# A change to a kernel

A Trainium2 kernel in raw Bass. Each change is traced through the code before it is run; then its result is given, and at the end why.

## The inputs

From the reference program:

~~~python
D_MODEL = 1024
BATCH = 1
SEQ = 256
DEPTH = 2
DEC_BATCH = 8
DEC_SEQ = 4
PAST_LEN = 1024
PAGE_SIZE = 128
N_MIXERS = 2
N_CHUNK_LAYERS = (DEPTH + 1) // 2
N_ATTN_LAYERS = DEPTH // 2
CHUNK = 128
CHUNK_WIDTH = D_MODEL
CHUNK_GROUPS = 4
CHUNK_GROUP_DIM = CHUNK_WIDTH // CHUNK_GROUPS
HEAD_DIM = 128
N_HEADS = D_MODEL // HEAD_DIM
N_KV_HEADS = N_HEADS // 2
KV_GROUP = N_HEADS // N_KV_HEADS
ROT_DIM = HEAD_DIM // 4
ROPE_THETA = 500000.0
MOBA_BLOCK = 256
MOBA_TOP_K = 3
Q_BLOCK = 8
N_EXPERT_GROUPS = 4
EXPERTS_PER_GROUP = 4
N_EXPERTS = N_EXPERT_GROUPS * EXPERTS_PER_GROUP
TOP_K_IN_GROUP = 2
D_EXPERT = D_MODEL // 4
NORM_EPS = 1e-6
NEG_INF = -1e30
kernel_name = 'hybrid_chunkmlp_moba_hmoe_step'
~~~

The reference program's inputs, by name, type and shape:

~~~text
x_prompt: float32 [1, 256, 1024]
x_sample: float32 [8, 4, 1024]
cache_k: float32 [1, 80, 128, 4, 128]
cache_v: float32 [1, 80, 128, 4, 128]
page_table: int32 [8, 8]
norm1: float32 [2, 1024]
norm2: float32 [2, 1024]
a_w_in: float32 [1, 1024, 2048]
a_g_v: float32 [1, 1024]
a_w_s: float32 [1, 4, 128, 128]
a_b_s: float32 [1, 4, 128]
a_w_out: float32 [1, 1024, 1024]
b_w_qkv: float32 [1, 1024, 2048]
b_q_norm: float32 [1, 128]
b_k_norm: float32 [1, 128]
b_w_o: float32 [1, 1024, 1024]
moe_w_group: float32 [2, 1024, 4]
moe_b_group: float32 [2, 4]
moe_w_router: float32 [2, 1024, 16]
moe_b_router: float32 [2, 16]
moe_w_gate: float32 [2, 16, 1024, 256]
moe_w_up: float32 [2, 16, 1024, 256]
moe_w_down: float32 [2, 16, 256, 1024]
~~~

## The kernel

This version passes the check below. Parts that the changes do not touch are left out, as marked.

~~~python
from contextlib import ExitStack
import concourse.bass as bass
# ... lines 3 to 8 stand in the diff
P = 128
EPS = 1e-6
NEG = -1e30
KV = 4
G = 2
NH = KV * G
ROT = 32
THETA = 500000.0
# ... lines 17 to 27 stand in the diff
class Chain:
    def __init__(self, eng, sem, base=0):
        self.eng, self.sem, self.base, self.n = eng, sem, base, 0
    def link(self, ins):
        self.n += 1
        ins.then_inc(self.sem, 1)
        self.eng.wait_ge(self.sem, self.base + self.n)
def hybrid_step(nc, t, o):
    D = t["x_prompt"].shape[2]
    TP = t["x_prompt"].shape[1]
    NB, TS = t["x_sample"].shape[0:2]
    TSA = NB * TS
    T = TP + TSA
    DEPTH = t["norm1"].shape[0]
    KT = D // P
    CH = TP // P
    NT = CH + 1
    NPAGE = t["page_table"].shape[1]
    NPOOL = t["cache_k"].shape[1]
    ROWK = KV * P
    NE = t["moe_w_gate"].shape[1]
    EF = t["moe_w_gate"].shape[3]
    FB = EF // P
    SCALE = float(P) ** -0.5
    NG = NB // GRP
    QC = NH * TS
    BLK = NPAGE * P // MOBA_BLOCK
    EP = 4
    R5 = EP + NE
    NR = NT * R5 // EP
# ... lines 58 to 60 left out
    tok = [(c * P, P) for c in range(CH)] + [(TP, TSA)]
    cols, NCONST = const_columns(T, TSA, TS)
    with ExitStack() as ctx:
        def sb(name, shape, dt=F32):
            return ctx.enter_context(nc.sbuf_tensor(name, shape, dt))
        def sem(name):
            return ctx.enter_context(nc.semaphore(name))
        PS = ctx.enter_context(nc.psum_tensor("PS", [P, 8, 512], F32))
        half_a = sb("half_a", [P, KT * D])
        half_b = sb("half_b", [P, KT * D])
        w_a = half_a[:, :].rearrange("p (k n) -> p k n", k=KT)
# ... lines 72 to 79 stand in the diff
        zT = sb("zT", [P, 2 * KT, T])
        tokbuf = sb("tokbuf", [P, NT, D])
        sq = sb("sq", [P, KT, T])
        cst = sb("cst", [P, NCONST])
        ones = sb("ones", [P, P])
# ... lines 85 to 98 left out
        lg = sb("lg", [P, NR, EP])
# ... lines 100 to 103 left out
        ex = sb("ex", [P, NR, EP])
        wsel = sb("wsel", [P, NR, EP])
        s_all = sb("s_all", [P, NR])
# ... lines 107 to 114 stand in the diff
        SnT = sb("SnT", [TSA, P])
        PnT = sb("PnT", [TSA, P])
        Sn = sb("Sn", [P, TSA])
        Pn = sb("Pn", [P, TSA])
# ... lines 119 to 124 left out
        cprod = shared[0:ROT, 0:2 * T].rearrange("p (s n) -> p s n", s=2)
        sprod = shared[0:ROT, 2 * T:4 * T].rearrange("p (s n) -> p s n", s=2)
# ... lines 127 to 134 stand in the diff
        ident = cst[:, cols["ident"]]
        keep_upper = cst[:, cols["keep_upper"]]
        causal_neg = cst[:, cols["causal_neg"]]
        cosT = cst[0:ROT, cols["cos"]]
        sinT = cst[0:ROT, cols["sin"]]
        rotate = cst[0:ROT, cols["rotate"]]
        own_causal = cst[0:TSA, cols["own_causal"]]
        own_neg = cst[:, cols["own_neg"]]
# ... lines 143 to 165 stand in the diff
                eng.wait_ge(S["xt_sb"], k + 1)
            elif n == 1:
                eng.wait_ge(S["z_sb"], k + 1)
# ... lines 169 to 175 stand in the diff
        NU = len(units)
        block = ctx.enter_context(nc.Block())
        @block.sync
        def _(sp):
            def load(dst, src, s):
                sp.dma_start(dst, src).then_inc(s, 16)
            def hold(s, value):
                sp.wait_ge(s, value)
                sp.sem_inc(S["held"], 1)
# ... lines 185 to 200 left out
            for l in range(DEPTH):
                load(w_route[:, l, :, 0:EP], t["moe_w_group"][l].rearrange("(k p) n -> p k n", p=P), S["small_in"])
                load(w_route[:, l, :, EP:R5], t["moe_w_router"][l].rearrange("(k p) n -> p k n", p=P), S["small_in"])
                load(b_route[:, l, 0:EP], t["moe_b_group"][l:l + 1, :], S["small_in"])
# ... lines 205 to 219 stand in the diff
            load(w_a, t["a_w_out"][0].rearrange("(k p) n -> p k n", p=P), S["w_out_in"])
            w_qkv = t["b_w_qkv"][0].rearrange("(k p) n -> p k n", p=P)
            sp.wait_ge(S["z"], 2 * KT)
            load(w_b, w_qkv[:, :, 0:D], S["w_q_in"])
            sp.wait_ge(S["vtok_sb"], 2 * NT)
            sp.dma_start(o["chunk"].rearrange("l b t d -> (l b t) d"), tokbuf[0:TSA, CH, :]).then_inc(S["chunk_out"], 16)
            sp.wait_ge(S["proj"], KT)
# ... lines 227 to 234 stand in the diff
                sp.dma_start(o[rows].rearrange("l a (c p) h d -> p (l a c) (h d)", p=P), src[:, 0:CH, :]).then_inc(S["rows_out"], 16)
            for rows, src in (("ks", ktok), ("vs", vrow)):
                sp.dma_start(o[rows].rearrange("l b t h d -> (l b t) (h d)"), src[0:TSA, CH, :]).then_inc(S["rows_out"], 16)
            sp.wait_ge(S["pages_in"], 16)
            sp.wait_ge(S["qkv"], 2 * KT)
# ... lines 240 to 245 left out
            with sp.Fori(0, NG) as g:
# ... lines 247 to 249 left out
                for bb in range(GRP):
                    hold(S["pv"], 1 + g * GRP + (bb - 1 if bb >= 2 else 0))
                    sequence(g * GRP + bb, v_pages[:, bb % 2], cv, s_v[bb % 2])
# ... lines 253 to 260 stand in the diff
            sp.wait_ge(S["chunk_out"], 16)
        @block.gpsimd
# ... lines 263 to 272 stand in the diff
                    pool.wait_ge(S["roped"], h - 1)
                pool.tensor_tensor(cprod[:, h % 2, :], zT[0:ROT, h, :], cosT, ALU.mult).then_inc(S["rcos"], 1)
# ... lines 275 to 280 stand in the diff
                for k in range(KT):
                    source_ready(act, n, k)
                    act.activation(sq[:, k, :], NORMS[n][0][:, k, :], ACT.Square).then_inc(S["squared"], 1)
            def root(n):
                act.wait_ge(S["meansq"], n + 1)
                act.activation(std[:, 0, :], PS[:, 7, 0:T], ACT.Sqrt, bias=eps[:, :]).then_inc(S["rooted"], 1)
# ... lines 287 to 299 stand in the diff
            for j in range(2 * KT):
                act.wait_ge(S["z"], j + 1)
                act.activation(zT[:, (j + KT) % (2 * KT), :], PS[:, j % 4, 0:T], ACT.Gelu_apprx_tanh).then_inc(S["z_sb"], 1)
                if j == KT - 1:
                    squares(1)
                if j == KT + 1:
# ... lines 306 to 311 stand in the diff
            root(3)
            for i in range(LH + 1):
                if i < LH:
# ... lines 315 to 317 left out
                    act.activation(sq[:, i % KT, :], zT[:, i, :], ACT.Square).then_inc(S["hsq"], 1)
# ... lines 319 to 325 left out
            for i in range(2 * NT):
                _, n = tok[i % NT]
# ... lines 328 to 344 left out
            with act.Fori(0, NG) as g:
# ... lines 346 to 350 left out
                for k in range(BLK):
                    w = slice(k * MOBA_BLOCK, (k + 1) * MOBA_BLOCK)
                    scores = PS[:, 6:8, :].rearrange("p a n -> p (a n)")
                    act.activation(Pd[:, w], scores[:, w], ACT.Exp, bias=dst[:, 16 + k:17 + k], scale=SCALE,
                                   accum_out=dst[:, 24 + k:25 + k]).then_inc(S["dexp"], 1)
                act.activation(Pn[:, :], Sn[:, :], ACT.Exp, bias=dst[:, 15:16], scale=SCALE,
                               accum_out=dst[:, 28:29]).then_inc(S["dexp"], 1)
                act.wait_ge(S["dpt"], g + 1)
# ... lines 359 to 371 stand in the diff
            def norm(n):
                src, col, dest = NORMS[n]
# ... lines 374 to 395 left out
            def route(l):
                link = chain.link
# ... lines 398 to 414 left out
                all5 = s_all[:, :].rearrange("p (c r) -> p c r", c=NT)
                rank5 = rank[:, :, :].rearrange("p (c r) n -> p c r n", c=NT)
                wsel5 = wsel[:, :, :].rearrange("p (c r) n -> p c r n", c=NT)
# ... lines 418 to 445 stand in the diff
                                PS[:, 2 + bb % 2, 0:NPAGE * QC].rearrange("p (j c) -> p j c", j=NPAGE)).then_inc(S["st_sb"], 1)
            dve.wait_ge(S["prep"], 1)
            dve.tensor_copy(gains[:, :], PS[:, 6, 0:5 * KT + 2]).then_inc(S["prep_sb"], 1)
            for k in range(KT):
                dve.wait_ge(S["xt"], k + 1)
                dve.tensor_copy(xT[:, k, :], PS[:, k % 4, 0:T]).then_inc(S["xt_sb"], 1)
# ... lines 452 to 462 left out
            for i in range(2 * NT):
                _, n = tok[i // 2]
# ... lines 465 to 467 left out
            for j in range(KT):
                dve.wait_ge(S["mixed"], j + 1)
                dve.tensor_tensor(uT[:, j, :], PS[:, j % 4, 0:T], uT[:, j, :], ALU.mult).then_inc(S["gated"], 1)
            project(0)
            dve.wait_ge(S["res"], KT)
# ... lines 473 to 479 stand in the diff
                    dve.wait_ge(S["qkv"], i + 1)
                    dve.tensor_copy(zT[:, i, :], PS[:, i % 4, 0:T]).then_inc(S["qkv_sb"], 1)
                h = i - 2
                if 0 <= h < LH:
                    col = 5 * KT + h // NH
# ... lines 485 to 515 left out
            with dve.Fori(0, NG) as g:
# ... lines 517 to 520 left out
                    dve.tensor_copy(kts[:, 0, :], PS[:, 0, :]).then_inc(S["kt_dve"], 1)
# ... lines 522 to 550 left out
                dve.tensor_copy(PnT[:, :], PS[0:TSA, 4, 0:P]).then_inc(S["dpt_dve"], 1)
                dve.wait_ge(S["pv"], 1 + (g + 1) * GRP)
                dve.tensor_copy(hT[:, :, bass.ds(TP + g * TG, TG)].rearrange("p h (b t) -> p h b t", b=GRP),
                                PS[:, 5, 0:P].rearrange("p (b h t) -> p h b t", b=GRP, h=NH)).then_inc(S["pv_sb"], 1)
            project(KT)
            dve.wait_ge(S["res"], 2 * KT)
# ... lines 557 to 562 stand in the diff
                for k in range(KT):
                    pe.wait_ge(S["squared"], n * KT + k + 1)
                    mm = pe.matmul(PS[:, 7, 0:T], mean_d[:, :], sq[:, k, :], start=(k == 0), stop=(k == KT - 1))
                mm.then_inc(S["meansq"], 1)
            def tiles(bank, w, col, src, s, ready=None):
                for k in range(KT):
                    if ready is not None:
                        pe.wait_ge(*ready(k))
                    mm = pe.matmul(PS[:, bank, 0:T], w[:, k, col:col + P], src[:, k, :], start=(k == 0), stop=(k == KT - 1))
# ... lines 572 to 577 left out
            def route(l):
                pe.wait_ge(S["normed"], ((2, 4)[l] + 1) * KT)
                for c, (at, n) in enumerate(tok):
                    out = PS[0:n, 6, c * R5:(c + 1) * R5]
                    pe.matmul(out, ones[0:1, 0:n], b_route[:, l, :], start=True, stop=False)
# ... lines 583 to 617 stand in the diff
                if k >= 4:
                    pe.wait_ge(S["xt_sb"], k - 3)
                for c, (at, n) in enumerate(tok):
                    mm = pe.transpose(PS[:, k % 4, at:at + n], tokbuf[0:n, c, k * P:(k + 1) * P], ident[0:n, 0:n])
                mm.then_inc(S["xt"], 1)
# ... lines 623 to 625 left out
            for j in range(4):
                mm = pe.transpose(PS[:, 5, j * P:(j + 1) * P], ws_in[:, j, :], ident)
# ... lines 628 to 643 left out
            for i in range(2 * NT):
                at, n = tok[i // 2]
                if i >= 2:
                    pe.wait_ge(S["vtok_sb"], i - 1)
                for j in range(4):
                    mm = pe.transpose(PS[0:n, 4 + i % 2, j * P:(j + 1) * P], vT[:, (i % 2) * 4 + j, at:at + n], ident)
# ... lines 650 to 652 left out
            for j in range(KT):
# ... lines 654 to 657 left out
                for c, (at, n) in enumerate(tok):
                    w = wsT[:, q, :] if c < CH else wsS[:, q, :]
                    mm = pe.matmul(PS[:, j % 4, at:at + n], tokbuf[0:n, c, j * P:(j + 1) * P], w,
                                   start=False, stop=True, skip_group_check=True)
                mm.then_inc(S["mixed"], 1)
            pe.wait_ge(S["w_out_in"], 16)
# ... lines 664 to 671 stand in the diff
                if i == KT:
                    pe.wait_ge(S["w_kv_in"], 16)
# ... lines 674 to 691 left out
            for i in range(2 * NT):
                at, n = tok[i % NT]
# ... lines 694 to 728 left out
            with pe.Fori(0, NG) as g:
# ... lines 730 to 760 left out
                for j in range(NPAGE):
                    mm = pe.transpose(PS[:, 6 + j // 4, (j % 4) * P:(j % 4 + 1) * P], ST[:, j, :], ident)
# ... lines 763 to 770 left out
                for bb in range(GRP):
                    pe.wait_ge(s_v[bb % 2], 16 * NPAGE * (2 * g + bb // 2 + 1))
                    for a in range(KV):
                        at = bb * QC + a * G * TS
# ... lines 775 to 778 left out
                        mm = pe.matmul(out, vrow[0:TSA, CH, a * P:(a + 1) * P], PnT[:, at:at + G * TS], start=False, stop=True)
                    mm.then_inc(S["pv"], 1)
            pe.wait_ge(S["pv_sb"], 1 + NG)
            pe.wait_ge(S["w_o_in"], 16)
# ... lines 783 to 798 stand in the diff
def constants(TP, NB, TS, past):
    import numpy as np
    TSA = NB * TS
    T = TP + TSA
    cols, n = const_columns(T, TSA, TS)
    c = np.zeros((P, n), np.float32)
    row, col = np.arange(P)[:, None], np.arange(P)[None, :]
# ... lines 806 to 808 left out
    half = ROT // 2
# ... lines 810 to 812 left out
    c[0:ROT, cols["cos"]] = np.tile(np.cos(ang), (2, 1))
    c[0:ROT, cols["sin"]] = np.tile(np.sin(ang), (2, 1))
# ... lines 815 to 822 left out
    for g in range(NB // GRP):
        b, s = GRP * g + row // (NH * TS), row % TS
        masks.append(np.where((q // TS == b) & (q % TS <= s), 0.0, NEG))
    c[:, cols["own_neg"]] = np.concatenate(masks, 1)
    j, i = np.arange(16) // 4, np.arange(16) % 4
# ... lines 828 to 833 stand in the diff
    import concourse.bacc as bacc
# ... lines 835 to 839 left out
    _, TP, D = inputs["x_prompt"].shape
    NB, TS, _ = inputs["x_sample"].shape
# ... lines 842 to 852 left out
~~~

## The check

Each version is built for the chip and then run in the instruction-level simulator with its race detector on. The run must end, and the outputs must be finite and agree with the reference within bounds. A version can fail by a data race, a semaphore race, a deadlock, NaN or inf, wrong values, a read of memory that it has not written, or a refusal by the build. The simulator fills memory that was never written with NaN and refuses most reads of bytes that still belong to an earlier tile.

## Change 1, to the kernel above

~~~diff
--- before.py
+++ after.py
@@ -3,6 +3,7 @@
 from concourse import mybir
 F32 = mybir.dt.float32
 I32 = mybir.dt.int32
+BF16 = mybir.dt.bfloat16
 ALU = mybir.AluOpType
 ACT = mybir.ActivationFunctionType
 AX = mybir.AxisListType
@@ -17,11 +18,15 @@
 TOP_BLOCKS = 3
 MOBA_BLOCK = 256
 GRP = 4
+SLOT = 64
+HALF = 512
 def const_columns(T, TSA, TS):
     at, out = 0, {}
     for name, n in (("ident", P), ("keep_upper", P), ("causal_neg", P), ("cos", T), ("sin", T),
                     ("rotate", ROT), ("own_causal", TSA), ("own_neg", TSA * TSA // (GRP * TS)),
-                    ("earlier", 16), ("later", 16), ("spread", TSA)):
+                    ("earlier", 16), ("later", 16), ("spread", TSA), ("before", P), ("limits", 4),
+                    ("expert_tri", 256), ("expert_slot", 16), ("extra_slot", 16), ("extra_items", 10),
+                    ("evens", 5), ("first_items", 16), ("lanes", 2 * P), ("halves", 2), ("marks", 18)):
         out[name] = slice(at, at + n)
         at += n
     return out, at
@@ -72,8 +77,7 @@
         w_b = half_b[:, :].rearrange("p (k n) -> p k n", k=KT)
         k_pages = half_a[:, :].rearrange("p (s j n) -> p s j n", s=2, j=NPAGE)
         v_pages = half_b[:, :].rearrange("p (s j n) -> p s j n", s=2, j=NPAGE)
-        ew_gate = [sb(f"ew_gate{u}", [P, KT, EF]) for u in range(2)]
-        ew_up = [sb(f"ew_up{u}", [P, KT, EF]) for u in range(2)]
+        ew_in = [sb(f"ew_in{u}", [P, KT, 2, EF]) for u in range(2)]
         ew_down = [sb(f"ew_down{u}", [P, FB, D]) for u in range(2)]
         xT = sb("xT", [P, KT, T])
         hT = sb("hT", [P, KT, T])
@@ -107,8 +111,35 @@
         s_two = sb("s_two", [P, NR])
         fac = sb("fac", [P, NT, EP])
         gates = sb("gates", [P, NT, NE])
-        gatesT = sb("gatesT", [NE, T])
-        gsel = sb("gsel", [NE, 2, T])
+        group_on = sb("group_on", [P, NT, EP])
+        chosen = sb("chosen", [P, NT, 2, NE])
+        chosen_any = sb("chosen_any", [P, NT, NE])
+        pick = sb("pick", [P, NT, 2, NE])
+        place = sb("place", [P, NT, NE])
+        past_slot = sb("past_slot", [P, NT, NE])
+        over = sb("over", [P, NE, 4])
+        extra = sb("extra", [P, NE])
+        tri = sb("tri", [P, NE * NE])
+        extra_at = sb("extra_at", [P, NE])
+        extra_off = sb("extra_off", [P, NE])
+        slots = sb("slots", [P, NT, 2])
+        gate2 = sb("gate2", [P, NT, 2])
+        gate_rest = sb("gate_rest", [P, NT, 2])
+        marks = sb("marks", [P, NT, 2, 6], BF16)
+        lanes = sb("lanes", [P, 2 * P], BF16)
+        late = tri[0:1, 0:10 * NE].rearrange("p (i e) -> p i e", i=10)
+        late_n = sb("late_n", [1, 10])
+        pairs_f = sb("pairs_f", [1, 8])
+        items = sb("items", [1, NE + 10], I32)
+        pairs = sb("pairs", [1, 1], I32)
+        table = sb("table", [P, 2, 6])
+        tok_off = sb("tok_off", [P, 4])
+        row_idx = sb("row_idx", [P, 2], I32)
+        next_out = sb("next_out", [P, 2], I32)
+        next_gate = sb("next_gate", [P, 2])
+        out_idx = [sb(f"out_idx{u}", [P, 1], I32) for u in range(2)]
+        in_idx = [sb(f"in_idx{u}", [P, 1], I32) for u in range(2)]
+        slot_gate = sb("slot_gate", [P, 2])
         qs = sb("qs", [P, NB * QC])
         stat = sb("stat", [P, 4, 2 * NH])
         dst = sb("dst", [P, 64])
@@ -127,8 +158,18 @@
         sq_flat = sq[:, :, :].rearrange("p k n -> p (k n)")
         ST = sq_flat[:, 0:NPAGE * P].rearrange("p (j c) -> p j c", j=NPAGE)
         Pd = sq_flat[:, NPAGE * P:2 * NPAGE * P]
-        silu = zT[:, 0:FB, :]
-        hid = zT[:, FB:2 * FB, :]
+        z_flat = zT[:, :, :].rearrange("p k n -> p (k n)")
+        x_slots = z_flat[:, 0:1024].rearrange("p (u n) -> p u n", u=2)
+        x_slotsT = z_flat[:, 1024:2048].rearrange("p (u j h n) -> p u j h n", u=2, j=4, h=2)
+        y_slots = z_flat[:, 2048:3072].rearrange("p (u n) -> p u n", u=2)
+        silu = z_flat[0:SLOT, 3072:3072 + EF]
+        hid = z_flat[0:SLOT, 3328:3328 + EF]
+        hidT = z_flat[:, 3584:3584 + FB * SLOT].rearrange("p (f n) -> p f n", f=FB)
+        hot = z_flat[:, 3712:3712 + 6 * P].bitcast(BF16).rearrange("p (c k n) -> p c k n", c=NT, k=2)
+        y_second = z_flat[:, 0:NT * D].rearrange("p (c n) -> p c n", c=NT)
+        x_rows = half_b[:, 0:NT * D].rearrange("p (c n) -> p c n", c=NT)
+        h_dram = nc.dram_tensor("h_rows", [T, D], F32, kind="Internal").ap()
+        y_dram = [nc.dram_tensor(f"y_rows{l}", [T, 2, D], F32, kind="Internal").ap() for l in range(DEPTH)]
         ktok = tokbuf[:, :, 0:ROWK]
         vrow = tokbuf[:, :, ROWK:2 * ROWK]
         uT, vT = zT[:, 0:KT, :], zT[:, KT:2 * KT, :]
@@ -143,23 +184,30 @@
         earlier = cst[:, cols["earlier"]]
         later = cst[:, cols["later"]]
         spread = cst[0:TS, cols["spread"]]
+        before = cst[:, cols["before"]]
+        limits = cst[:, cols["limits"]]
+        expert_tri = cst[:, cols["expert_tri"]]
+        expert_slot = cst[:, cols["expert_slot"]]
+        extra_slot = cst[:, cols["extra_slot"]]
+        halves = cst[:, cols["halves"]]
         names = """x_in const_in small_in pages_in w_v_in w_u_in w_out_in w_q_in w_kv_in w_o_in
             fill prep prep_sb xt xt_sb squared meansq rooted recip normed
             z z_sb vtok vtok_sb mixed gated proj res chunk_out
-            logits shifted exped routed gT gT_sb gsel_sb gb gu silued upped hid_sb down added dve_step
+            logits shifted exped picked counted sent hrows hrows_sb h_out yback_in ysum yt added dve_step
+            xrows xrows_sb hrows_t
             qkv qkv_sb hsq hms hroot hrec hnormed rot rcos rsin roped kvt kvt_sb rows_out gathered
             ps pneg pexp pnorm pt pt_sb po po_sb
             kt kt_dve kt_act sc st_sb sn sn_sb snr S_up dstep dbias dexp dnorm dpt dpt_act dpt_dve pv pv_sb
-            y y_sb y_out held""".split()
+            y_sum y_out held pe_held pool_held y_sum_pool""".split()
         S = {n: sem("s_" + n) for n in names}
-        FROM_ONE = "upped hid_sb added kt sc kt_dve kt_act st_sb pv pv_sb".split()
-        s_eg = [sem(f"s_eg{u}") for u in range(2)]
-        s_eu = [sem(f"s_eu{u}") for u in range(2)]
-        s_ed = [sem(f"s_ed{u}") for u in range(2)]
+        FROM_ONE = "kt sc kt_dve kt_act st_sb pv pv_sb".split()
+        E = [{n: sem(f"e{l}_{n}") for n in """step slid planned xt xt_sb gu silued hid ht ht_sb dn y_sb hot tab idx out
+              in0 in1 w0 w1 wd0 wd1 sc0 sc1""".split()} for l in range(DEPTH)]
+        AHEAD = {"xt_sb": 2, "hid": 2, "ht_sb": 2, "y_sb": 2}
         s_k = [sem(f"s_k{u}") for u in range(2)]
         s_v = [sem(f"s_v{u}") for u in range(2)]
         NORMS = [(xT, 0, hT), (vT, 4 * KT, vT), (xT, 2 * KT, hT), (xT, KT, hT), (xT, 3 * KT, hT)]
-        ADDS = KT * NE
+        ISTEPS = 4
         DSTEPS = 12
         def source_ready(eng, n, k):
             if n == 0:
@@ -169,7 +217,7 @@
             elif n == 2:
                 eng.wait_ge(S["res"], k + 1)
             elif n == 3:
-                eng.wait_ge(S["added"], 1 + ADDS - KT + k + 1)
+                eng.wait_ge(S["added"], k + 1)
             else:
                 eng.wait_ge(S["res"], KT + k + 1)
         units = [(h, c) for h in range(NH) for c in range(CH)]
@@ -205,15 +253,27 @@
                 load(b_route[:, l, EP:R5], t["moe_b_router"][l:l + 1, :], S["small_in"])
             load(pages[:, :], t["page_table"].rearrange("b (a n) -> a (b n)", a=1), S["pages_in"])
             def expert(l, e, u):
-                for dst, name, s in ((ew_gate, "moe_w_gate", s_eg), (ew_up, "moe_w_up", s_eu), (ew_down, "moe_w_down", s_ed)):
-                    load(dst[u][:, :, :], t[name][l, bass.ds(e, 1)].rearrange("a (k p) n -> p (a k) n", p=P), s[u])
+                for f, name in enumerate(("moe_w_gate", "moe_w_up")):
+                    load(ew_in[u][:, :, f, :], t[name][l, bass.ds(e, 1)].rearrange("a (k p) n -> p (a k) n", p=P), E[l][f"w{u}"])
+                load(ew_down[u][:, :, :], t["moe_w_down"][l, bass.ds(e, 1)].rearrange("a (k p) n -> p (a k) n", p=P), E[l][f"wd{u}"])
             def experts(l):
-                with sp.Fori(0, NE // 2 - 1) as i:
+                sp.wait_ge(S["hrows_sb"], 2 * NT * (l + 1))
+                sp.dma_start(h_dram[0:TP, :].rearrange("(c p) d -> p c d", p=P), tokbuf[:, 0:CH, :]).then_inc(S["h_out"], 16)
+                sp.dma_start(h_dram[TP:T, :], tokbuf[0:TSA, CH, :]).then_inc(S["h_out"], 16)
+                sp.wait_ge(E[l]["planned"], 1)
+                n = sp.value_load(pairs[0:1, 0:1], min_val=NE // 2, max_val=NE // 2 + 5)
+                with sp.Fori(0, n - 1) as i:
                     for u in range(2):
-                        done = l * NE + 2 * i + u + 1
-                        hold(S["gu"], FB * done)
-                        hold(S["down"], KT * done)
-                        expert(l, 2 * i + 2 + u, u)
+                        e = sp.value_load(items[0:1, bass.ds(2 * i + 2 + u, 1)], min_val=0, max_val=NE - 1)
+                        hold(E[l]["dn"], 2 * i + u + 1)
+                        expert(l, e, u)
+                for u in range(2):
+                    hold(E[l][f"sc{u}"], 16 * n)
+                    hold(E[l][f"in{u}"], 16 * n + 16)
+                hold(E[l]["xt_sb"], AHEAD["xt_sb"] + 2 * n + 1)
+                for k, dst in enumerate((tokbuf, y_second)):
+                    load(dst[:, 0:CH, :], y_dram[l][0:TP, k, :].rearrange("(c p) d -> p c d", p=P), S["yback_in"])
+                    load(dst[0:TSA, CH, :], y_dram[l][TP:T, k, :], S["yback_in"])
             for u in range(2):
                 expert(0, u, u)
             sp.wait_ge(S["z"], KT)
@@ -227,8 +287,6 @@
             load(w_a, w_qkv[:, :, D:2 * D], S["w_kv_in"])
             experts(0)
             for u in range(2):
-                sp.wait_ge(S["gu"], FB * (NE - 1 + u))
-                sp.wait_ge(S["down"], KT * (NE - 1 + u))
                 expert(1, u, u)
             sp.wait_ge(S["kvt_sb"], 2 * NT)
             for rows, src in (("kp", ktok), ("vp", vrow)):
@@ -253,8 +311,10 @@
             sp.wait_ge(S["kt"], 1 + NB * NPAGE)
             load(w_a, t["b_w_o"][0].rearrange("(k p) n -> p k n", p=P), S["w_o_in"])
             experts(1)
-            sp.wait_ge(S["y_sb"], 2 * NT)
+            sp.wait_ge(S["y_sum"], 1)
+            sp.wait_ge(S["y_sum_pool"], 1)
             sp.dma_start(o["yp"].rearrange("a (c p) d -> p (a c) d", p=P), tokbuf[:, 0:CH, :]).then_inc(S["y_out"], 16)
+            sp.wait_ge(S["y_sum"], 2)
             sp.dma_start(o["ys"].rearrange("b t d -> (b t) d"), tokbuf[0:TSA, CH, :]).then_inc(S["y_out"], 16)
             sp.wait_ge(S["y_out"], 32)
             sp.wait_ge(S["rows_out"], 64)
@@ -263,10 +323,47 @@
         def _(pool):
             for n in FROM_ONE:
                 pool.sem_inc(S[n], 1)
+            for l in range(DEPTH):
+                for n, ahead in AHEAD.items():
+                    pool.sem_inc(E[l][n], ahead)
             for tile, value in ((ones, 1.0), (mean_d, 1.0 / D), (mean_h, 1.0 / P), (eps, EPS)):
                 pool.memset(tile[:, :], value).then_inc(S["fill"], 1)
-            pool.memset(lg[:, :, :], 0.0).then_inc(S["fill"], 1)
+            for tile in (lg, place, past_slot):
+                pool.memset(tile[:, :, :], 0.0).then_inc(S["fill"], 1)
             pool.wait_ge(S["const_in"], 16)
+            pool.tensor_copy(lanes[:, :], cst[:, cols["lanes"]]).then_inc(S["fill"], 1)
+            pool.tensor_copy(marks[:, :, :, 0:3], cst[:, cols["marks"]].rearrange("p (c k n) -> p c k n", c=NT, k=2)).then_inc(S["fill"], 1)
+            pool.tensor_copy(items[:, 0:NE], cst[0:1, cols["first_items"]]).then_inc(S["fill"], 1)
+            def experts(l):
+                def hold(s, value):
+                    pool.wait_ge(s, value)
+                    pool.sem_inc(S["pool_held"], 1)
+                def gather(u):
+                    pool.indirect_dma_start(out=x_slots[:, u, :], out_offset=None, in_=h_dram.rearrange("t (h n) -> (t h) n", h=2),
+                                            in_offset=bass.IndirectOffsetOnAxis(ap=in_idx[u][:, 0:1], axis=0),
+                                            bounds_check=2 * T - 1, oob_is_err=False).then_inc(E[l][f"in{u}"], 16)
+                pool.wait_ge(S["h_out"], 32 * (l + 1))
+                pool.wait_ge(E[l]["planned"], 1)
+                n = pool.value_load(pairs[0:1, 0:1], min_val=NE // 2, max_val=NE // 2 + 5)
+                pool.wait_ge(E[l]["idx"], 1)
+                for u in range(2):
+                    gather(u)
+                with pool.Fori(0, n) as i:
+                    hold(E[l]["idx"], i + 2)
+                    for u in range(2):
+                        hold(E[l]["xt"], 2 * i + u + 1)
+                        gather(u)
+                    for u in range(2):
+                        hold(E[l]["y_sb"], AHEAD["y_sb"] + 2 * i + u + 1)
+                        pool.indirect_dma_start(out=y_dram[l].rearrange("t k (h n) -> (t k h) n", h=2),
+                                                out_offset=bass.IndirectOffsetOnAxis(ap=out_idx[u][:, 0:1], axis=0),
+                                                in_=y_slots[:, u, :], in_offset=None,
+                                                bounds_check=4 * T - 1, oob_is_err=False).then_inc(E[l][f"sc{u}"], 16)
+                for u in range(2):
+                    pool.wait_ge(E[l][f"in{u}"], 16 * n + 16)
+                    pool.wait_ge(E[l][f"sc{u}"], 16 * n)
+                pool.sem_inc(S["pool_held"], 1)
+            experts(0)
             for h in range(LH):
                 pool.wait_ge(S["hnormed"], h + 1)
                 if h >= 2:
@@ -275,6 +372,12 @@
             pool.wait_ge(S["roped"], NH)
             pool.tensor_copy(qs[:, :].rearrange("p (b h t) -> p b h t", b=NB, h=NH),
                              zT[:, 0:NH, TP:T].rearrange("p h (b t) -> p b h t", b=NB)).then_inc(S["gathered"], 1)
+            experts(1)
+            pool.wait_ge(S["yback_in"], 2 * 4 * 16)
+            pool.wait_ge(S["xrows_sb"], 2 * NT)
+            pool.tensor_tensor(tokbuf[:, 1, :], tokbuf[:, 1, :], y_second[:, 1, :], ALU.add).then_inc(S["ysum"], 1)
+            pool.wait_ge(S["ysum"], 1)
+            pool.tensor_tensor(tokbuf[:, 1, :], tokbuf[:, 1, :], x_rows[:, 1, :], ALU.add).then_inc(S["y_sum_pool"], 1)
         @block.scalar
         def _(act):
             def squares(n):
@@ -287,13 +390,21 @@
             def route(l):
                 act.wait_ge(S["shifted"], l + 1)
                 act.activation(ex[:, :, :], ex[:, :, :], ACT.Exp).then_inc(S["exped"], 1)
+            def rows(src_sem, base, dst, done):
+                for i in range(2 * NT):
+                    _, n = tok[i // 2]
+                    act.wait_ge(S[src_sem], base + i + 1)
+                    act.copy(dst[0:n, i // 2, (i % 2) * HALF:(i % 2 + 1) * HALF], PS[0:n, i % 4, :]).then_inc(S[done], 1)
             def experts(l):
-                with act.Fori(0, NE // 2) as i:
+                act.wait_ge(E[l]["planned"], 1)
+                n = act.value_load(pairs[0:1, 0:1], min_val=NE // 2, max_val=NE // 2 + 5)
+                with act.Fori(0, n) as i:
                     for u in range(2):
-                        e = l * NE + 2 * i + u
-                        for f in range(FB):
-                            act.wait_ge(S["gu"], e * FB + f + 1)
-                            act.activation(silu[:, f, :], PS[:, 2 * f, 0:T], ACT.Silu).then_inc(S["silued"], 1)
+                        act.wait_ge(E[l]["gu"], 2 * i + u + 1)
+                        act.activation(silu, PS[0:SLOT, 2 + u, 0:EF], ACT.Silu).then_inc(E[l]["silued"], 1)
+                        act.wait_ge(E[l]["dn"], 2 * i + u + 1)
+                        act.wait_ge(E[l][f"sc{u}"], 16 * i)
+                        act.copy(y_slots[:, u, :], PS[:, 5 + u, :]).then_inc(E[l]["y_sb"], 1)
             act.wait_ge(S["fill"], 5)
             squares(0)
             root(0)
@@ -306,6 +417,8 @@
                     root(1)
             squares(2)
             root(2)
+            act.wait_ge(S["chunk_out"], 16)
+            rows("hrows", 0, tokbuf, "hrows_sb")
             route(0)
             experts(0)
             squares(3)
@@ -359,13 +472,11 @@
                 act.copy(PdT[:, 0:4, :].rearrange("p j c -> p (j c)"), PS[:, 0, :]).then_inc(S["dpt_act"], 1)
             squares(4)
             root(4)
+            act.wait_ge(S["rows_out"], 64)
+            rows("hrows", 2 * NT, tokbuf, "hrows_sb")
             route(1)
+            rows("xrows", 0, x_rows, "xrows_sb")
             experts(1)
-            act.wait_ge(S["rows_out"], 64)
-            for i in range(2 * NT):
-                _, n = tok[i // 2]
-                act.wait_ge(S["y"], i + 1)
-                act.copy(tokbuf[0:n, i // 2, (i % 2) * 512:(i % 2 + 1) * 512], PS[0:n, i % 4, :]).then_inc(S["y_sb"], 1)
         @block.vector
         def _(dve):
             chain = Chain(dve, S["dve_step"])
@@ -418,28 +529,108 @@
                 link(dve.scalar_tensor_tensor(out=fac[:, :, :], in0=rank5[:, :, 0, :], scalar=1.0, in1=two5[:, :, 1:5],
                                               op0=ALU.is_lt, op1=ALU.mult))
                 link(dve.tensor_tensor(fac[:, :, :], fac[:, :, :], all5[:, :, 0:1].to_broadcast([P, NT, EP]), ALU.mult))
-                dve.tensor_tensor(gates[:, :, :].rearrange("p c (r n) -> p c r n", n=EP), wsel5[:, :, 1:5, :],
-                                  fac[:, :, :].unsqueeze(3).to_broadcast([P, NT, EP, EP]), ALU.mult).then_inc(S["routed"], 1)
-                dve.wait_ge(S["gT"], l + 1)
-                dve.tensor_copy(gatesT[:, :], PS[0:NE, 7, 0:T]).then_inc(S["gT_sb"], 1)
-                dve.wait_ge(S["gT_sb"], l + 1)
+                four = [P, NT, EP, EP]
+                link(dve.tensor_tensor(gates[:, :, :].rearrange("p c (r n) -> p c r n", n=EP), wsel5[:, :, 1:5, :],
+                                       fac[:, :, :].unsqueeze(3).to_broadcast(four), ALU.mult))
+                link(dve.tensor_scalar(group_on[:, :, :], rank5[:, :, 0, :], 1.0, None, ALU.is_lt))
+                for k in range(2):
+                    last = dve.scalar_tensor_tensor(out=chosen[:, :, k, :].rearrange("p c (r n) -> p c r n", n=EP),
+                                                    in0=rank5[:, :, 1:5, :], scalar=float(k),
+                                                    in1=group_on[:, :, :].unsqueeze(3).to_broadcast(four),
+                                                    op0=ALU.is_equal, op1=ALU.mult)
+                link(last)
+                dve.tensor_tensor(chosen_any[:, :, :], chosen[:, :, 0, :], chosen[:, :, 1, :], ALU.add).then_inc(S["picked"], 1)
+                dve.wait_ge(S["fill"], 10)
+                two = [P, NT, 2, NE]
+                link(dve.tensor_tensor(pick[:, :, :, :], chosen[:, :, :, :], gates[:, :, :].unsqueeze(2).to_broadcast(two), ALU.mult))
+                link(dve.tensor_reduce(gate2[:, :, :], pick[:, :, :, :], AX.X, ALU.add))
+                link(dve.tensor_copy(marks[:, :, :, 3], gate2[:, :, :]))
+                link(dve.tensor_tensor(gate_rest[:, :, :], gate2[:, :, :], marks[:, :, :, 3], ALU.subtract))
+                link(dve.tensor_copy(marks[:, :, :, 4], gate_rest[:, :, :]))
+                link(dve.tensor_tensor(marks[:, :, :, 5], gate_rest[:, :, :], marks[:, :, :, 4], ALU.subtract))
+                dve.wait_ge(S["counted"], l + 1)
+                before_me = PS[:, 7, 0:NT * NE].rearrange("p (c n) -> p c n", c=NT)
+                per_expert = PS[:, 7, NT * NE:(NT + 1) * NE]
+                link(dve.tensor_tensor(over[:, :, :], per_expert.unsqueeze(2).to_broadcast([P, NE, 4]),
+                                       limits.unsqueeze(1).to_broadcast([P, NE, 4]), ALU.is_gt))
+                link(dve.tensor_reduce(extra[:, :], over[:, :, :], AX.X, ALU.add))
+                link(dve.tensor_tensor(tri[:, :].rearrange("p (a b) -> p a b", a=NE), extra[:, :].unsqueeze(1).to_broadcast([P, NE, NE]),
+                                       expert_tri.rearrange("p (a b) -> p a b", a=NE), ALU.mult))
+                link(dve.tensor_reduce(extra_at[:, :], tri[:, :].rearrange("p (a b) -> p a b", a=NE), AX.X, ALU.add))
+                link(dve.scalar_tensor_tensor(out=extra_off[:, :], in0=extra_at[:, :], scalar=float(SLOT), in1=extra_slot,
+                                              op0=ALU.mult, op1=ALU.add))
+                three = [P, NT, NE]
+                for c, (_, m) in enumerate(tok):
+                    dve.tensor_scalar(past_slot[0:m, c, :], before_me[0:m, c, :], SLOT - 0.5, None, ALU.is_gt)
+                    last = dve.tensor_tensor(place[0:m, c, :], before_me[0:m, c, :], expert_slot[0:m, :], ALU.add)
+                link(last)
+                link(dve.tensor_tensor(past_slot[:, :, :], past_slot[:, :, :], extra_off[:, :].unsqueeze(1).to_broadcast(three), ALU.mult))
+                link(dve.tensor_tensor(place[:, :, :], place[:, :, :], past_slot[:, :, :], ALU.add))
+                link(dve.tensor_tensor(pick[:, :, :, :], chosen[:, :, :, :], place[:, :, :].unsqueeze(2).to_broadcast(two), ALU.mult))
+                dve.tensor_reduce(slots[:, :, :], pick[:, :, :, :], AX.X, ALU.add)
+                link(dve.tensor_tensor(extra_at[:, :], extra_at[:, :], extra[:, :], ALU.add))
+                link(dve.tensor_tensor(late[:, :, :], extra_at[0:1, :].unsqueeze(1).to_broadcast([1, 10, NE]),
+                                       cst[0:1, cols["extra_items"]].unsqueeze(2).to_broadcast([1, 10, NE]), ALU.is_le))
+                dve.tensor_reduce(late_n[:, :], late[:, :, :], AX.X, ALU.add)
+                link(dve.tensor_scalar(pairs_f[:, 0:5], cst[0:1, cols["evens"]], extra_at[0:1, NE - 1:NE], None, ALU.is_lt))
+                link(dve.tensor_reduce(pairs_f[:, 5:6], pairs_f[:, 0:5], AX.X, ALU.add))
+                dve.tensor_scalar(items[:, NE:NE + 10], late_n[:, :], float(NE - 1), None, ALU.min)
+                dve.tensor_scalar(pairs[:, :], pairs_f[:, 5:6], float(NE // 2), None, ALU.add).then_inc(E[l]["planned"], 1)
+                dve.wait_ge(E[l]["planned"], 1)
+            def one_hot(l, done):
+                for c, (_, m) in enumerate(tok):
+                    for k in range(2):
+                        last = dve.tensor_scalar(hot[0:m, c, k, :], lanes[0:m, :], slots[0:m, c, k:k + 1], None, ALU.is_equal)
+                last.then_inc(E[l]["hot"], 1)
+                dve.wait_ge(E[l]["hot"], done)
+                dve.tensor_scalar(slots[:, :, :], slots[:, :, :], -2.0 * SLOT, None, ALU.add).then_inc(E[l]["slid"], 1)
+            def indices(l, at):
+                tab = PS[:, 7, 0:16].rearrange("p (u n) -> p u n", u=2)
+                step = Chain(dve, E[l]["step"], at)
+                link = step.link
+                link(dve.tensor_copy(table[:, :, :], tab[:, :, 0:6]))
+                link(dve.scalar_tensor_tensor(out=tok_off[:, 0:2], in0=table[:, :, 0], scalar=-float(P), in1=table[:, :, 1],
+                                              op0=ALU.mult, op1=ALU.add))
+                for u in range(2):
+                    last = dve.tensor_scalar(in_idx[u][:, :], tok_off[:, u:u + 1], 2.0, halves[:, 0:1], ALU.mult, ALU.add)
+                last.then_inc(E[l]["idx"], 1)
+                link(dve.scalar_tensor_tensor(out=tok_off[:, 2:4], in0=tok_off[:, 0:2], scalar=2.0, in1=table[:, :, 2],
+                                              op0=ALU.mult, op1=ALU.add))
+                dve.tensor_scalar(next_out[:, :], tok_off[:, 2:4], 2.0, halves[:, 1:2], ALU.mult, ALU.add)
+                link(dve.tensor_reduce(next_gate[:, :], table[:, :, 3:6], AX.X, ALU.add))
+                assert step.n == ISTEPS
             def experts(l):
-                with dve.Fori(0, NE // 2) as i:
+                el = E[l]
+                n = dve.value_load(pairs[0:1, 0:1], min_val=NE // 2, max_val=NE // 2 + 5)
+                def x_tile(u, done):
+                    dve.wait_ge(el["xt"], done)
+                    dve.tensor_copy(x_slotsT[:, u], PS[:, u, :].rearrange("p (j h n) -> p j h n", j=4, h=2)).then_inc(el["xt_sb"], 1)
+                one_hot(l, 1)
+                dve.wait_ge(el["tab"], 1)
+                indices(l, 0)
+                x_tile(0, 1)
+                with dve.Fori(0, n) as i:
                     for u in range(2):
-                        e = l * NE + 2 * i + u
-                        dve.tensor_scalar(gsel[:, u, :], gatesT[:, :], cst[0:NE, bass.ds(2 * i + u, 1)], None,
-                                          ALU.mult).then_inc(S["gsel_sb"], 1)
-                        for f in range(FB):
-                            dve.wait_ge(S["silued"], e * FB + f + 1)
-                            dve.tensor_tensor(silu[:, f, :], PS[:, 2 * f + 1, 0:T], silu[:, f, :], ALU.mult).then_inc(S["upped"], 1)
-                            if f == 0:
-                                dve.wait_ge(S["gb"], e + 1)
-                            dve.wait_ge(S["upped"], 1 + e * FB + f + 1)
-                            dve.tensor_tensor(hid[:, f, :], PS[:, 4, 0:T], silu[:, f, :], ALU.mult).then_inc(S["hid_sb"], 1)
-                        dve.wait_ge(S["added"], 1 + e * KT)
-                        for ob in range(KT):
-                            dve.wait_ge(S["down"], e * KT + ob + 1)
-                            dve.tensor_tensor(xT[:, ob, :], PS[:, 5 + ob % 2, 0:T], xT[:, ob, :], ALU.add).then_inc(S["added"], 1)
+                        dve.wait_ge(el[f"sc{u}"], 16 * i)
+                        dve.tensor_copy(out_idx[u][:, :], next_out[:, u:u + 1])
+                    dve.tensor_copy(slot_gate[:, :], next_gate[:, :]).then_inc(el["out"], 1)
+                    dve.wait_ge(el["out"], i + 1)
+                    dve.wait_ge(el["tab"], i + 1)
+                    dve.wait_ge(el["slid"], i + 1)
+                    one_hot(l, i + 2)
+                    for u in range(2):
+                        q = 2 * i + u
+                        dve.wait_ge(el["silued"], q + 1)
+                        dve.scalar_tensor_tensor(out=hid, in0=PS[SLOT:2 * SLOT, 2 + u, 0:EF], scalar=slot_gate[0:SLOT, u:u + 1],
+                                                 in1=silu, op0=ALU.mult, op1=ALU.mult).then_inc(el["hid"], 1)
+                        x_tile(1 - u, q + 2)
+                        dve.wait_ge(el["ht"], q + 1)
+                        dve.tensor_copy(hidT, PS[:, 4, 0:FB * SLOT].rearrange("p (f n) -> p f n", f=FB)).then_inc(el["ht_sb"], 1)
+                        if u == 0:
+                            dve.wait_ge(el["tab"], i + 2)
+                            for v in range(2):
+                                dve.wait_ge(el[f"in{v}"], 16 * i + 16)
+                            indices(l, ISTEPS * (i + 1))
             def store_scores(base, bb):
                 dve.wait_ge(S["sc"], 1 + base + (bb + 1) * NPAGE)
                 dve.tensor_copy(ST[:, :, bb * QC:(bb + 1) * QC],
@@ -473,7 +664,13 @@
             norm(2)
             route(0)
             experts(0)
-            dve.wait_ge(S["added"], 1 + ADDS)
+            dve.wait_ge(S["yback_in"], 4 * 16)
+            for c, (_, m) in enumerate(tok):
+                dve.tensor_tensor(tokbuf[0:m, c, :], tokbuf[0:m, c, :], y_second[0:m, c, :], ALU.add).then_inc(S["yt"], 1)
+            for k in range(KT):
+                dve.wait_ge(S["hrows_t"], k + 1)
+                dve.tensor_tensor(xT[:, k, :], PS[:, k % 4, 0:T], xT[:, k, :], ALU.add).then_inc(S["added"], 1)
+            dve.wait_ge(S["added"], KT)
             norm(3)
             for i in range(2 * KT + 1):
                 if i < 2 * KT:
@@ -557,6 +754,11 @@
             norm(4)
             route(1)
             experts(1)
+            dve.wait_ge(S["yback_in"], 2 * 4 * 16)
+            dve.wait_ge(S["xrows_sb"], 2 * NT)
+            for c, (_, m) in ((0, tok[0]), (CH, tok[CH])):
+                chain.link(dve.tensor_tensor(tokbuf[0:m, c, :], tokbuf[0:m, c, :], y_second[0:m, c, :], ALU.add))
+                dve.tensor_tensor(tokbuf[0:m, c, :], tokbuf[0:m, c, :], x_rows[0:m, c, :], ALU.add).then_inc(S["y_sum"], 1)
         @block.tensor
         def _(pe):
             def mean_squares(n):
@@ -583,35 +785,74 @@
                     for k in range(KT):
                         mm = pe.matmul(out, hT[:, k, at:at + n], w_route[:, l, k, :], start=False, stop=(k == KT - 1))
                 mm.then_inc(S["logits"], 1)
-                pe.wait_ge(S["routed"], l + 1)
+                rows(hT, "hrows", "hrows_sb", 2 * NT * l)
+                pe.wait_ge(S["picked"], l + 1)
                 for c, (at, n) in enumerate(tok):
-                    mm = pe.transpose(PS[0:NE, 7, at:at + n], gates[0:n, c, :], ident[0:n, 0:n])
-                mm.then_inc(S["gT"], 1)
+                    for b in range(c + 1):
+                        m = tok[b][1]
+                        pe.matmul(PS[0:n, 7, c * NE:(c + 1) * NE], before[0:m, 0:n] if b == c else ones[0:m, 0:n],
+                                  chosen_any[0:m, b, :], start=(b == 0), stop=(b == c))
+                for c, (at, n) in enumerate(tok):
+                    mm = pe.matmul(PS[:, 7, NT * NE:(NT + 1) * NE], ones[0:n, :], chosen_any[0:n, c, :],
+                                   start=(c == 0), stop=(c == CH))
+                mm.then_inc(S["counted"], 1)
+            def rows(src, s, taken, base):
+                for i in range(2 * NT):
+                    at, n = tok[i // 2]
+                    if i >= 4:
+                        pe.wait_ge(S[taken], base + i - 3)
+                    for j in range(4):
+                        mm = pe.transpose(PS[0:n, i % 4, j * P:(j + 1) * P], src[:, (i % 2) * 4 + j, at:at + n], ident)
+                    mm.then_inc(S[s], 1)
             def experts(l):
-                with pe.Fori(0, NE // 2) as i:
+                el = E[l]
+                pe.wait_ge(el["planned"], 1)
+                pairs_n = pe.value_load(pairs[0:1, 0:1], min_val=NE // 2, max_val=NE // 2 + 5)
+                def table_of(ready):
+                    pe.wait_ge(el["hot"], ready)
                     for u in range(2):
-                        e = l * NE + 2 * i + u
-                        arrived = 16 * (l * (NE // 2) + i + 1)
-                        pe.wait_ge(s_eg[u], arrived)
-                        pe.wait_ge(s_eu[u], arrived)
-                        pe.wait_ge(S["upped"], 1 + e * FB)
+                        for c, (_, m) in enumerate(tok):
+                            for k in range(2):
+                                mm = pe.matmul(PS[:, 7, 8 * u:8 * u + 6], hot[0:m, c, k, u * P:(u + 1) * P], marks[0:m, c, k, :],
+                                               start=(c == 0 and k == 0), stop=(c == CH and k == 1))
+                    mm.then_inc(el["tab"], 1)
+                def rows_up(u, gathered, q):
+                    pe.wait_ge(el[f"in{u}"], gathered)
+                    pe.wait_ge(el["xt_sb"], q + 1)
+                    for j in range(4):
+                        mm = pe.transpose(PS[:, u, j * P:(j + 1) * P], x_slots[:, u, j * P:(j + 1) * P], ident)
+                    mm.then_inc(el["xt"], 1)
+                table_of(1)
+                rows_up(0, 16, 0)
+                with pe.Fori(0, pairs_n) as i:
+                    for u in range(2):
+                        q = 2 * i + u
+                        pe.wait_ge(el[f"w{u}"], 32 * (i + 1))
+                        pe.wait_ge(el["xt_sb"], AHEAD["xt_sb"] + q + 1)
+                        pe.wait_ge(el["hid"], q + 1)
+                        for k in range(KT):
+                            for f in range(2):
+                                mm = pe.matmul(PS[f * SLOT:(f + 1) * SLOT, 2 + u, 0:EF], x_slotsT[:, u, k % 4, k // 4, :],
+                                               ew_in[u][:, k, f, :], start=(k == 0), stop=(k == KT - 1))
+                        mm.then_inc(el["gu"], 1)
+                        if u == 0:
+                            pe.wait_ge(el["idx"], i + 1)
+                            table_of(i + 2)
+                        rows_up(1 - u, 16 * (i + 1 + u), q + 1)
+                        pe.wait_ge(el["hid"], AHEAD["hid"] + q + 1)
+                        pe.wait_ge(el["ht_sb"], AHEAD["ht_sb"] + q)
+                        pe.sem_inc(S["pe_held"], 1)
                         for f in range(FB):
-                            for bank, w in ((2 * f, ew_gate[u]), (2 * f + 1, ew_up[u])):
-                                for k in range(KT):
-                                    mm = pe.matmul(PS[:, bank, 0:T], w[:, k, f * P:(f + 1) * P], hT[:, k, :],
-                                                   start=(k == 0), stop=(k == KT - 1))
-                            mm.then_inc(S["gu"], 1)
-                        pe.wait_ge(S["gsel_sb"], e + 1)
-                        pe.wait_ge(S["hid_sb"], 1 + e * FB)
-                        pe.matmul(PS[:, 4, 0:T], ones[0:NE, :], gsel[:, u, :], start=True, stop=True).then_inc(S["gb"], 1)
-                        pe.wait_ge(s_ed[u], arrived)
-                        pe.wait_ge(S["hid_sb"], 1 + (e + 1) * FB)
-                        for ob in range(KT):
-                            pe.wait_ge(S["added"], 1 + e * KT + (ob - 1 if ob >= 2 else 0))
-                            for f in range(FB):
-                                mm = pe.matmul(PS[:, 5 + ob % 2, 0:T], ew_down[u][:, f, ob * P:(ob + 1) * P], hid[:, f, :],
-                                               start=(f == 0), stop=(f == FB - 1))
-                            mm.then_inc(S["down"], 1)
+                            mm = pe.transpose(PS[:, 4, f * SLOT:(f + 1) * SLOT], hid[:, f * P:(f + 1) * P], ident[0:SLOT, 0:SLOT])
+                        mm.then_inc(el["ht"], 1)
+                        pe.wait_ge(el[f"wd{u}"], 16 * (i + 1))
+                        pe.wait_ge(el["ht_sb"], AHEAD["ht_sb"] + q + 1)
+                        pe.wait_ge(el["y_sb"], q + 1)
+                        for f in range(FB):
+                            for half in range(2):
+                                mm = pe.matmul(PS[half * SLOT:(half + 1) * SLOT, 5 + u, :], hidT[:, f, :],
+                                               ew_down[u][:, f, half * HALF:(half + 1) * HALF], start=(f == 0), stop=(f == FB - 1))
+                        mm.then_inc(el["dn"], 1)
             pe.wait_ge(S["const_in"], 16)
             pe.wait_ge(S["x_in"], 32)
             for k in range(KT):
@@ -664,8 +905,14 @@
             project(0, uT, lambda k: (S["gated"], k + 1))
             mean_squares(2)
             route(0)
-            pe.wait_ge(S["gT_sb"], 1)
             experts(0)
+            pe.wait_ge(S["yt"], NT)
+            for k in range(KT):
+                if k >= 4:
+                    pe.wait_ge(S["added"], k - 3)
+                for c, (at, n) in enumerate(tok):
+                    mm = pe.transpose(PS[:, k % 4, at:at + n], tokbuf[0:n, c, k * P:(k + 1) * P], ident[0:n, 0:n])
+                mm.then_inc(S["hrows_t"], 1)
             mean_squares(3)
             pe.wait_ge(S["w_q_in"], 16)
             for i in range(2 * KT):
@@ -783,16 +1030,10 @@
             project(KT, hT)
             mean_squares(4)
             route(1)
-            pe.wait_ge(S["gT_sb"], 2)
+            pe.wait_ge(S["hrows_sb"], 4 * NT)
+            rows(xT, "xrows", "xrows_sb", 0)
+            pe.wait_ge(S["xrows_sb"], 2 * NT)
             experts(1)
-            pe.wait_ge(S["added"], 1 + 2 * ADDS)
-            for i in range(2 * NT):
-                at, n = tok[i // 2]
-                if i >= 4:
-                    pe.wait_ge(S["y_sb"], i - 3)
-                for j in range(4):
-                    mm = pe.transpose(PS[0:n, i % 4, j * P:(j + 1) * P], xT[:, (i % 2) * 4 + j, at:at + n], ident)
-                mm.then_inc(S["y"], 1)
 INPUTS = ["x_prompt", "x_sample", "cache_k", "cache_v", "page_table", "norm1", "norm2", "a_w_in", "a_g_v", "a_w_s",
           "a_b_s", "a_w_out", "b_w_qkv", "b_q_norm", "b_k_norm", "b_w_o", "moe_w_group", "moe_b_group",
           "moe_w_router", "moe_b_router", "moe_w_gate", "moe_w_up", "moe_w_down"]
@@ -828,6 +1069,24 @@
     c[:, cols["earlier"]] = i < j
     c[:, cols["later"]] = i > j
     c[0:TS, cols["spread"]] = np.arange(TS)[:, None] == q % TS
+    c[:, cols["before"]] = row < col
+    c[:, cols["limits"]] = SLOT * np.arange(1, 5)
+    e = np.arange(16)
+    c[:, cols["expert_tri"]] = (e[None, :] < e[:, None]).reshape(1, -1)
+    c[:, cols["expert_slot"]] = SLOT * e
+    c[:, cols["extra_slot"]] = SLOT * (15 - e)
+    c[:, cols["extra_items"]] = np.arange(10)
+    c[:, cols["evens"]] = 2 * np.arange(5)
+    c[:, cols["first_items"]] = e
+    c[:, cols["lanes"]] = np.tile(np.arange(SLOT), 4) + SLOT * (np.arange(2 * P) // P)
+    nt = TP // P + 1
+    half = (row[:, 0] >= SLOT).astype(np.float32)
+    c[:, cols["halves"]] = np.stack([2 * P * nt + half, 4 * P * nt + half], 1)
+    marks = np.zeros((P, nt, 2, 3), np.float32)
+    marks[..., 0] = nt - np.arange(nt)[None, :, None]
+    marks[..., 1] = row[:, :, None]
+    marks[..., 2] = np.arange(2)[None, None, :]
+    c[:, cols["marks"]] = marks.reshape(P, -1)
     return c
 def kernel(**inputs):
     import numpy as np
~~~

### Trace

1. Hunks in order.
- Constants: BF16, SLOT=64, HALF=512, and 727 more `cst` columns.
- Tiles: `ew_in` replaces the gate and up pairs. `gatesT` and `gsel` go; routing, index and gate tiles come.
- Views: `x_slots`, `x_slotsT`, `y_slots`, `silu`, `hid`, `hidT`, `hot` and `y_second` over zT, `x_rows` over half_b, DRAM `h_rows` and `y_rows`.
- Semaphores: per-layer `E[l]`, `AHEAD`, a shorter `FROM_ONE`.
- SP: stores h rows, loops over `n - 1` pairs, reads y rows back.
- Pool: fills, gathers, scatters, last sum for chunk 1.
- ACT: `rows`, silu, y copies.
- DVE: slot plan, `one_hot`, `indices`, slotted experts, sums.
- PE: counts, tables, slotted matmuls, transposes back; banks 0-7.
- Host constants.

2. Sizes. T=288, NT=3, zT is 16*288=4608 words. `x_slots` is 0-1024, `x_slotsT` 1024-2048, `y_slots` 2048-3072, `silu` to 3328, `hid` to 3584, `hidT` to 3712, and `hot` 768 words to 4480, which is 1536 bf16 = 3*2*256. `y_second` covers 0-3072. `ew_in` is 32768 bytes for the pair, as gate and up were. Constants add 2908 bytes, and the new small tiles roughly replace the 3456 bytes of `gatesT` and `gsel`. Several allocations are left out, so no total can be formed. Semaphores: 93 in S, 48 in E, 4 others, 145 of the 256 on the core, of which some are reserved.

3. Plan arithmetic. `extra` counts limits 64, 128, 192, 256 below the expert's count; at most 576/64=9 extras, and `pairs` is 8 plus at most 5. An overflow place is before + 64e + 64*extra_at + 64*(15-e) = 64*(16+extra_at) + (before-64), right. `late` counts experts whose inclusive sum is <= i, giving the item's expert. The largest item index SP reads is 2(n-2)+2+1=25, inside 26. `late` reuses `tri` only after its reduce was linked.

4. Are unlinked writes read too early? `slots` is followed by linked ops before `one_hot`; `late_n` is followed by two links before `items`; `chosen` k=0 is covered by k=1's link. In `indices`, `next_out` is followed by the linked `next_gate`. Links there: table, tok_off 0:2, tok_off 2:4, next_gate = 4 = ISTEPS. In `one_hot`, `slots` is rewritten after `hot`, and the next trip waits `slid` i+1. Closed.

5. Invalid rows of chunk 2 (32-127): `place` and `past_slot` are memset, and DVE waits `fill` 10, which is 4+3+3. PSUM counts are read only `[0:m]`; the per-expert count is written on all partitions by `ones[0:n, :]`. Masks `hot[0:m...]` and `marks[0:m...]` stay on valid rows. No unwritten read.

6. Indices. A filled slot has table (3-c, row, k): tok_off=-128(3-c)+row, times 2 plus 768+half gives 2t+half. Output gives 4t+2k+half. An empty slot gives 768+half > 575 and 1536+half > 1151, so both transfers skip it. Does a skipped row leave unwritten bytes in `x_slots`? zT 0-1024 was written over all 288 columns by the gated u in layer 0 and by the Q heads in layer 1, finite. Its gate is 0. Each token and k has one slot, so every `y_rows` row is written. Closed.

7. Layout. Partition 64h+n holds half h of slot n; transpose j gives columns (h,n), and k uses `[k % 4, k // 4]`, that is j=k%4, h=k//4. Down output at partitions 64*half matches the y rows. bf16 holds 0-127 exactly, and three pieces carry the gate.

8. Accumulation: gate and up groups are open together in bank 2+u, on partitions 0-63 and 64-127. By the Trainium skill's PSUM page, the bits are cleared per bank and the quadrants written, so `start` of one does not touch the other. The down halves are alike. Table groups and counts in bank 7 run one after another. `hid` reads PSUM from 64 and SBUF `silu` from 0, one SBUF tensor input, and the scalar starts at 0 too. The Vector engine page's refusal concerns differing SBUF starts, so it does not apply.

9. Before the expert loop. PE waits `normed`, then transposes hT into banks 0-3, paced by `hrows_sb` i-3. ACT waits `chunk_out` (layer 0) or `rows_out` 64 (layer 1) before overwriting tokbuf. ACT does `rows` before `Exp`; PE issues logits and rows before waiting `picked`, so no cycle. SP stores after `hrows_sb` 6 or 12, and Pool waits `h_out` 32 or 64, the full total. In layer 1 PE waits `hrows_sb` 12 before reusing the banks, and `xrows_sb` 6 before `experts(1)`. Half_b's pages were consumed by PE earlier.

10. Loop, i=0. `tab`=1, `idx`=1, gathers bring `in0`=`in1`=16. PE `rows_up(0,16,0)` needs `xt_sb`>=1, has 2. DVE copies tile 0: 3. PE gu(0) needs `xt_sb` 3, `hid` 1, `w0` 32. DVE has written `hot` to 2, so `table_of(2)` proceeds after `idx` 1. `rows_up(1,16,1)` gives `xt` 2; DVE does hid (3), x_tile(1,2), then waits `ht` 1, which PE gives on `hid` 3 and `ht_sb` 2. DVE waits `tab` 2 and `in`>=16, writes `idx` 2; Pool gathers on `xt` 1 and 2. PE u=1 needs `in0`>=32. No cycle.

11. Middle trip i=4: DVE waits `sc`>=64, `tab` 5, `slid` 5, `hot` 6. PE q=8 writes bank 2 after `hid` of q=7; bank 5 waits `y_sb`>=9, real 7, so q=6 is copied. `ht_sb`>=10 means q=7 left bank 4. `in_idx` is rewritten only after `in`>=80, the gathers that used it. Last trip: `xt_sb`=2+1+2n, which is SP's wait; `in` ends at 16n+16 and `sc` at 16n, matching the waits.

12. Can one wait be met by mixed increments? A gather on `in{u}` is issued after `xt`, which PE raised after the previous full `in{u}`. A scatter follows ACT's `sc{u}` wait. Two weight DMAs share `w{u}` but the wait is the whole 32. This meets the DMA page's warning on intermediate counts.

13. WAR on shared buffers. gu(q+1) follows PE's wait for hid(q), so `silu` is free. `hid` is rewritten after gu(q+1), which is behind transpose(q) on PE, in order by the PSUM page. `hidT` is written after `ht(q)`, behind `dn(q-1)`. x_tile(1-u) follows `silued` q, hence gu(q). Weights reload after `dn`. `out_idx` waits `sc`; Pool's scatter follows `y_sb`, hence `ht_sb`, hence the copy of `out_idx`.

14. Are two scatters in flight to one `y_rows` a race? Pool issues u=0 and then u=1 without waiting `sc0`. Rows are distinct, because (t,k) lies in one slot. Actual bytes are disjoint; whether the detector looks by row or by whole tensor is not shown. This stays a risk, not a finding.

15. Ending. SP reads y back after `sc`, `in` and `xt_sb`, so zT 0-3072 is free and tokbuf's store was ordered through `h_out`. `yback_in` is 64, then 128. DVE sums, PE transposes on `yt` 3 with `added` k-3, and norm 3 reads `added` k+1. In layer 1 DVE takes chunks 0 and 2, Pool chunk 1; SP's `yp` waits both and `ys` waits `y_sum` 2. The removed expert(1) waits on `gu` and `down` are replaced by the `sc` wait, which follows every `dn`.

16. Weighing. No fault follows from the printed lines. The riskiest access is the rewrite of `in_idx` and `x_slots` under running gathers, closed by `dve.wait_ge(el[f"in{v}"], 16 * i + 16)` and Pool's hold on `xt`. What remains is the detector's view of the paired scatters and the unprinted space total. The forecast is a pass.

Verdict before the run: it passes the check (chance of passing: 77 in 100).

### Result

The version passed the check.

## Why change 1 passed

A near version failed with a semaphore race:

~~~text
SemaphoreRace: SP (I-637) waits for semaphore $187 s_y_sum >= 2, which can be met by DVE (I-2418) (incremented it to 1), Pool (I-847) (incremented it to 2) and also by DVE (I-2418) (incremented it to 1), DVE (I-2421) (incremented it to 3): on hardware the wait may pass after either.
~~~

From that version to this one:

~~~diff
--- before.py
+++ after.py
@@ -199,5 +199,5 @@
             ps pneg pexp pnorm pt pt_sb po po_sb
             kt kt_dve kt_act sc st_sb sn sn_sb snr S_up dstep dbias dexp dnorm dpt dpt_act dpt_dve pv pv_sb
-            y_sum y_out held pe_held pool_held""".split()
+            y_sum y_out held pe_held pool_held y_sum_pool""".split()
         S = {n: sem("s_" + n) for n in names}
         FROM_ONE = "kt sc kt_dve kt_act st_sb pv pv_sb".split()
@@ -312,7 +312,8 @@
             load(w_a, t["b_w_o"][0].rearrange("(k p) n -> p k n", p=P), S["w_o_in"])
             experts(1)
+            sp.wait_ge(S["y_sum"], 1)
+            sp.wait_ge(S["y_sum_pool"], 1)
+            sp.dma_start(o["yp"].rearrange("a (c p) d -> p (a c) d", p=P), tokbuf[:, 0:CH, :]).then_inc(S["y_out"], 16)
             sp.wait_ge(S["y_sum"], 2)
-            sp.dma_start(o["yp"].rearrange("a (c p) d -> p (a c) d", p=P), tokbuf[:, 0:CH, :]).then_inc(S["y_out"], 16)
-            sp.wait_ge(S["y_sum"], 3)
             sp.dma_start(o["ys"].rearrange("b t d -> (b t) d"), tokbuf[0:TSA, CH, :]).then_inc(S["y_out"], 16)
             sp.wait_ge(S["y_out"], 32)
@@ -377,5 +378,5 @@
             pool.tensor_tensor(tokbuf[:, 1, :], tokbuf[:, 1, :], y_second[:, 1, :], ALU.add).then_inc(S["ysum"], 1)
             pool.wait_ge(S["ysum"], 1)
-            pool.tensor_tensor(tokbuf[:, 1, :], tokbuf[:, 1, :], x_rows[:, 1, :], ALU.add).then_inc(S["y_sum"], 1)
+            pool.tensor_tensor(tokbuf[:, 1, :], tokbuf[:, 1, :], x_rows[:, 1, :], ALU.add).then_inc(S["y_sum_pool"], 1)
         @block.scalar
         def _(act):
~~~

The tight place is the last store. `tokbuf` chunks 0 and 2 are summed by DVE and chunk 1 by Pool, and nothing orders the two engines. SP stores chunks 0 and 1 as `yp`.

In the near version both engines raised `y_sum`, and SP waited for `y_sum` >= 2. The message gives two ways to reach it: DVE I-2418 with Pool I-847, or DVE I-2418 with DVE I-2421. In the second, chunk 1 may be unsummed when `yp` is read.

Here Pool's last add raises `y_sum_pool`. SP waits `sp.wait_ge(S["y_sum"], 1)` and `sp.wait_ge(S["y_sum_pool"], 1)` before `yp`, then `sp.wait_ge(S["y_sum"], 2)` before `ys`. DVE alone raises `y_sum`, for chunk 0 and then for chunk `CH`, so each value names one add.

The deciding rule is the message's: a wait must not be reachable by different sets of increments. In the expert loops, each wait on `sc{u}`, `in{u}`, `w{u}` or `wd{u}` takes the full count, and a further gather or scatter on its semaphore is issued only behind the earlier one's full count. This agrees with the Trainium skill's DMA page on shared semaphores. The pass settles nothing about the chip.

The trace in hindsight. The forecast was right. Steps 10 to 13 did most of the work, with slot, bank and count orders that recount correctly. Step 15 states the split that matters, "SP's `yp` waits both and `ys` waits `y_sum` 2", but step 12's question about mixed increments was put only to the DMA semaphores, never to `y_sum`. Step 16 named another access as the riskiest. The result settles step 14's doubt about the paired scatters for this checker, and the space total of step 2, which rested on left-out allocations.

To carry over. When a final sum is split between two engines and a third engine stores it, check that each wait's value can be reached by one set of increments only. Give each producing engine its own semaphore when nothing orders them.
